# A change to a kernel

A Trainium2 kernel in raw Bass. Each change is traced through the code before it is run; then its result is given, and at the end why.

## The inputs

From the reference program:

~~~python
D_MODEL = 1024
BATCH = 1
SEQ = 512
DEPTH = 2
DEC_BATCH = 8
DEC_SEQ = 8
PAST_LEN = 256
PAGE_SIZE = 128
HEAD_DIM = 64
CONV_K = 4
RMS_EPS = 1e-6
MLP_HIDDEN = 4 * D_MODEL
QUERY_BLOCK = 128
N_AB = (DEPTH + 1) // 2
N_CD = DEPTH // 2
SSM_HEADS = D_MODEL // 64
SSM_HEAD_DIM = 64
SSM_INNER = SSM_HEADS * SSM_HEAD_DIM
SSM_GROUPS = 2
SSM_STATE = 128
SSM_CONV_DIM = SSM_INNER + 2 * SSM_GROUPS * SSM_STATE
SSM_CHUNK = 128
NSA_HEADS = D_MODEL // 64
NSA_KV_HEADS = 2
NSA_REP = NSA_HEADS // NSA_KV_HEADS
NSA_BLOCK = 64
NSA_TOPK = 16
NSA_WINDOW = 512
NSA_CMP_HIDDEN = 256
GDN_HEADS = D_MODEL // 128
GDN_HEAD_DIM = 128
GDN_WIDTH = GDN_HEADS * GDN_HEAD_DIM
GDN_CHUNK = 64
DIL_PATTERNS = ((128, 1), (512, 4), (2048, 16))
DIL_GROUPS = len(DIL_PATTERNS)
DIL_HEADS_PER_GROUP = 8
AB_IN = SSM_INNER + SSM_CONV_DIM + SSM_HEADS + NSA_HEADS * HEAD_DIM + 6 * NSA_KV_HEADS * HEAD_DIM + 3 * NSA_HEADS
AB_MIX = SSM_INNER + NSA_HEADS * HEAD_DIM
NEG = -1e30
~~~

The reference program's inputs, by name, type and shape:

~~~text
x_prompt: float32 [1, 512, 1024]
x_sample: float32 [8, 8, 1024]
cache_ssm_conv: float32 [1, 8, 3, 1536]
state_ssm: float32 [1, 8, 16, 64, 128]
cache_nsa_kv: float32 [1, 20, 128, 4, 2, 64]
cache_nsa_win_kv: float32 [1, 8, 256, 2, 2, 64]
cache_gdn_conv: float32 [1, 8, 3, 3072]
state_gdn: float32 [1, 8, 8, 128, 128]
cache_dil0_kv: float32 [1, 8, 128, 2, 8, 64]
cache_dil1_kv: float32 [1, 8, 256, 2, 8, 64]
cache_dil2_kv: float32 [1, 8, 256, 2, 8, 64]
page_table: int32 [8, 2]
norm_mix_pre: float32 [2, 1024]
norm_mix_post: float32 [2, 1024]
norm_mlp_pre: float32 [2, 1024]
norm_mlp_post: float32 [2, 1024]
mlp_w1: float32 [2, 1024, 4096]
mlp_w2: float32 [2, 4096, 1024]
ab_w_in: float32 [1, 1024, 4416]
ab_w_out: float32 [1, 2048, 1024]
ssm_conv_w: float32 [1, 4, 1536]
ssm_conv_b: float32 [1, 1536]
ssm_dt_bias: float32 [1, 16]
ssm_a_log: float32 [1, 16]
ssm_d: float32 [1, 16]
ssm_norm_w: float32 [1, 1024]
nsa_pe_k: float32 [1, 64, 64]
nsa_pe_v: float32 [1, 64, 64]
nsa_ck_w1: float32 [1, 4096, 256]
nsa_ck_w2: float32 [1, 256, 64]
nsa_cv_w1: float32 [1, 4096, 256]
nsa_cv_w2: float32 [1, 256, 64]
cd_w_in: float32 [1, 1024, 8720]
cd_w_out: float32 [1, 1536, 1024]
gdn_conv_w: float32 [1, 4, 3072]
gdn_dt_bias: float32 [1, 8]
gdn_a_log: float32 [1, 8]
gdn_norm_w: float32 [1, 128]
~~~

## The kernel

This version passes the check below. Parts that the changes do not touch are left out, as marked.

~~~python
from contextlib import ExitStack, contextmanager
import numpy as np
import concourse.bass as bass
from concourse import mybir
F32 = mybir.dt.float32
F32R = mybir.dt.float32r
I32 = mybir.dt.int32
ALU = mybir.AluOpType
ACT = mybir.ActivationFunctionType
AX = mybir.AxisListType
P = 128
D = 1024
KT = D // P
SEQ = 512
NB, NS = 8, 8
TS = NB * NS
NT = SEQ // P
TT = NT + 1
TOK = SEQ + TS
HALF = TOK // 2
TP = TT * P
# ... lines 22 to 63 left out
def stage(nc, *names):
    at = nc.next_id()
    sems = [nc.alloc_semaphore(f"{name}_{at}") for name in names]
    with nc.Block(no_gpsimd_drain=True) as block:
        yield (block, *sems)
    nc.clear_and_free_semaphores(sems)
    nc.all_engine_barrier()
def bc(ap, axis, n):
    u = ap.unsqueeze(axis)
    shape = list(u.shape)
    shape[axis] = n
    return u.to_broadcast(shape)
# ... lines 76 to 80 left out
def plan_chunks(K):
    plan = []
    K.at = {}
    def cols(w, c0, n, units):
# ... lines 85 to 146 left out
    K.chunks = plan
    K.end, K.split_at, K.split_chunks = [], [], []
    done = 0
    for n, (_, _, units, split, _) in enumerate(plan):
# ... lines 151 to 155 left out
    K.hi_sent = K.lo_sent = 0
# ... lines 157 to 160 left out
    K.high_slot, K.high_free, held = [], [], {}
    for i, n in enumerate(K.split_chunks):
        at = i % (HIGHS + 2) if n in wide else i % HIGHS
# ... lines 164 to 171 left out
    at = K.high_slot[i]
    return K.WH[:, at, 0:used] if at < HIGHS else K.WX[:, at - HIGHS, 0:used]
def fill_ring(K, sp, last):
    while K.issued <= min(last, len(K.chunks) - 1):
# ... lines 176 to 178 left out
        kt, cols, _, _, parts = K.chunks[n]
        W = slot(K.WR, n, RING, kt, cols)
# ... lines 181 to 183 left out
def chunk_wait(K, pe, n):
    kt, cols = K.chunks[n][:2]
    pe.wait_ge(K.w_landed[n % RING], landed(K, n))
    return slot(K.WR, n, RING, kt, cols)
def split_high(K, act, last):
    while K.hi_sent < len(K.split_chunks) and K.split_chunks[K.hi_sent] <= last:
        i = K.hi_sent
        n = K.split_chunks[i]
        used = K.chunks[n][0] * K.chunks[n][1]
# ... lines 193 to 197 left out
def split_low(K, pool, last):
    while K.lo_sent < len(K.split_chunks) and K.split_chunks[K.lo_sent] <= last:
        i = K.lo_sent
        n = K.split_chunks[i]
        used = K.chunks[n][0] * K.chunks[n][1]
# ... lines 203 to 206 left out
def split_wait(K, pe, n):
    kt, cols = K.chunks[n][:2]
# ... lines 209 to 213 left out
    act.activation(ss, ss, ACT.Ln, scale=1.0 / n, bias=K.eps[0:ss.shape[0], :]).then_inc(link, 1)
    act.wait_ge(link, 1)
    return act.activation(ss, ss, ACT.Exp, scale=-0.5)
def half_of(b):
    return slice(b * HALF, (b + 1) * HALF)
def first_norm(nc, K, HW):
    XS = K.YT[:, 0:KT, :].rearrange("p k n -> p (k n)").rearrange("p (t d) -> p t d", t=TT)
    table = K.table
    with ExitStack() as ctx:
        SQ = ctx.enter_context(nc.sbuf_tensor("fn_sq", [P, 2, TOK], F32))
        SS = ctx.enter_context(nc.sbuf_tensor("fn_ss", [P, TOK], F32))
        RS = ctx.enter_context(nc.sbuf_tensor("fn_rs", [P, TOK], F32))
# ... lines 226 to 232 left out
            def _(sp):
                sp.wait_ge(K.table_in, 16)
                for b in range(NB):
                    for n in range(PAGES):
                        page = sp.value_load(table[0:1, b * PAGES + n:b * PAGES + n + 1], min_val=0,
                                             max_val=K.n_phys - 1)
                        sp.dma_start(K.past[b, n * PAGE:(n + 1) * PAGE, :],
                                     K.nsa_kv[0].rearrange("n r k g d -> n r (k g d)")[bass.ds(page, 1), :, :]
                                     .rearrange("n r c -> (n r) c")).then_inc(K.past_in, 16)
# ... lines 242 to 308 left out
            def _(pool):
                pool.memset(K.HT[:, :, TOK:TP], 0.0).then_inc(padded, 1)
                pool.wait_ge(padded, 1)
                pool.tensor_copy(K.HH[:, :, TOK:TP], K.HT[:, :, TOK:TP]).then_inc(padded, 1)
                pool.wait_ge(padded, 2)
                pool.tensor_copy(K.HTr[:, :, TOK:TP], K.HT[:, :, TOK:TP]).then_inc(padded, 1)
                split_low(K, pool, 0)
# ... lines 316 to 322 left out
def proj_matmuls(K, pe, W, mode, at, pair):
# ... lines 324 to 331 left out
        rows, n = TILES[at][1], wh.shape[2]
# ... lines 333 to 336 left out
def project(nc, K, name, units, masks=None, sync=None):
# ... lines 338 to 341 left out
    first = K.end[units[0][0] - 1]
    with stage(nc, f"{name}_act", f"{name}_dve") as (block, act_done, dve_done):
        sem = {"act": act_done, "dve": dve_done}
        @block.sync
        def _(sp):
            if sync:
                sync(sp, act_done, dve_done, done_by)
            fill_ring(K, sp, units[-1][0] + RING)
        @block.gpsimd
        def _(pool):
            if masks:
                masks.draw(pool)
            split_low(K, pool, units[-1][0] + 1)
        @block.tensor
        def _(pe):
            for i, (chunk, mode, at, eng, _) in enumerate(units):
                if i == 0 or units[i - 1][0] != chunk:
                    W = split_wait(K, pe, chunk)
                if i >= 4:
                    e = units[i - 4][3]
                    pe.wait_ge(sem[e], done_by[e][i - 3])
                proj_matmuls(K, pe, W, mode, at, i % 4).then_inc(K.mm, 1)
# ... lines 364 to 371 left out
        def _(act):
            evacuate(act, "act")
        @block.vector
        def _(dve):
            if masks:
                masks.build(K, dve)
            evacuate(dve, "dve")
# ... lines 379 to 384 left out
def initialise(nc, K):
    with ExitStack() as ctx:
        def tmp(name, shape, dt=I32):
            return ctx.enter_context(nc.sbuf_tensor(name, shape, dt))
# ... lines 389 to 399 left out
            def _(sp):
                XS = K.YT[:, 0:KT, :].rearrange("p k n -> p (k n)").rearrange("p (t d) -> p t d", t=TT)
                sp.dma_start(XS[:, 0:NT, :], K.x_prompt[0].rearrange("(t p) d -> p t d", p=P)).then_inc(K.x_in, 16)
                sp.dma_start(XS[0:TS, NT, :], K.x_sample.rearrange("b s d -> (b s) d")).then_inc(K.x_in, 16)
                fill_ring(K, sp, RING - 1)
            @block.scalar
            def _(act):
                for i, w in enumerate((K.norm_mix_pre[0], K.norm_mlp_pre[0], K.norm_mix_pre[1], K.norm_mlp_pre[1],
                                       K.norm_mix_post[0], K.norm_mlp_post[0], K.norm_mix_post[1], K.norm_mlp_post[1])):
                    act.dma_start(K.norm_rows[i * KT:(i + 1) * KT, :], w.rearrange("(k p) -> k p", p=P)).then_inc(K.small_in, 16)
                load_conv_rows(act, K, K.conv_rows, K.ssm_conv[0], K.ssm_conv_w[0], K.ssm_conv_b[0], [(0, 0, SCONV)], K.small_in)
                act.dma_start(K.table[:], K.page_table.rearrange("b n -> (b n)").unsqueeze(0)).then_inc(K.table_in, 16)
            @block.gpsimd
            def _(pool):
                pool.memset(K.eps[:], EPS).then_inc(x_zero, 1)
                pool.memset(K.ones[:], 1.0).then_inc(x_zero, 1)
                pool.iota(diff[:], [[1, P]], base=1024, channel_multiplier=-1).then_inc(iota_done, 1)
                pool.iota(fi[:], [[1, P]], base=0, channel_multiplier=0).then_inc(iota_done, 1)
                pool.iota(pi[:], [[0, P]], base=0, channel_multiplier=1).then_inc(iota_done, 1)
                pool.iota(cb[:], [[P, NT], [-HD, NBLK]], base=1 - HD, channel_multiplier=1).then_inc(iota_done, 1)
                pool.iota(selc[:], [[1, TS]], base=0, channel_multiplier=0).then_inc(iota_done, 1)
                pool.iota(step[:], [[0, 1]], base=0, channel_multiplier=1).then_inc(iota_done, 1)
# ... lines 422 to 455 left out
class SampleMasks:
    def __init__(self, nc, ctx, rows, groups):
        self.rows, self.groups = rows, groups
        self.own, self.own2, self.own3 = (ctx.enter_context(nc.sbuf_tensor(f"i{rows}_own{i}", [P, 15, NS], I32)) for i in range(3))
        self.step = ctx.enter_context(nc.sbuf_tensor(f"i{rows}_row", [P, 1], I32))
        self.drawn, self.link = (ctx.enter_context(nc.semaphore(f"{n}{rows}")) for n in ("own_drawn", "own_link"))
# ... lines 462 to 489 left out
class LevelMasks:
    def __init__(self, nc, ctx):
        self.diff, self.xr, self.fi, self.pi, self.t1, self.t2, self.lo = (
            ctx.enter_context(nc.sbuf_tensor(f"l_{n}", [P, P], I32)) for n in ("diff", "xr", "fi", "pi", "t1", "t2", "lo"))
        self.drawn, self.link = (ctx.enter_context(nc.semaphore(n)) for n in ("level_drawn", "level_link"))
# ... lines 495 to 508 left out
class DilatedMasks:
    def __init__(self, nc, ctx):
        def tmp(name, shape):
            return ctx.enter_context(nc.sbuf_tensor(f"j_{name}", shape, I32))
# ... lines 513 to 517 left out
        self.drawn, self.link = (ctx.enter_context(nc.semaphore(n)) for n in ("dil_drawn", "dil_link"))
# ... lines 519 to 559 left out
def load_conv_rows(eng, K, rows, hist_dram, w_dram, b_dram, cols, sem):
    nh = NB * (CONVK - 1)
    for to, at, n in cols:
        eng.dma_start(rows[0:nh, to:to + n], hist_dram[:, :, at:at + n].rearrange("b s c -> (b s) c")).then_inc(sem, 16)
        eng.dma_start(rows[nh:nh + CONVK, to:to + n], w_dram[:, at:at + n]).then_inc(sem, 16)
    if b_dram is not None:
        eng.dma_start(rows[nh + CONVK:nh + CONVK + 1, :], b_dram.unsqueeze(0)).then_inc(sem, 16)
def turn_conv_rows(K, pe, rows, bank, n_ch, n):
# ... lines 568 to 574 stand in the diff
    XW = 2 * (PW + NB * SW)
    XC = work[:, 0:XW].rearrange("p (s n) -> p s n", s=2)
# ... lines 577 to 584 stand in the diff
        @block.gpsimd
        def _(pool):
            for j in range(2):
                pool.memset(XC[:, j, 0:CONVK - 1], 0.0).then_inc(zeroed, 1)
            pool.memset(SX[:, :, TOK:TP], 0.0).then_inc(zeroed, 1)
            split_low(K, pool, last_chunk + 1)
        @block.tensor
        def _(pe):
# ... lines 593 to 601 stand in the diff
        @block.scalar
        def _(act):
            for u in range(n_ch):
                if u % 2 == 0:
                    split_high(K, act, first + u // 2 + 1)
                act.wait_ge(K.mm, before + u + 1)
                if u >= 2:
# ... lines 609 to 621 stand in the diff
            dve.wait_ge(zeroed, 3)
            n = 0
            for u in range(n_ch):
                dve.wait_ge(raw_ready, 4 * (u + 1))
                s = XC[:, u % 2, PW:].rearrange("p (b s) -> p b s", b=NB)
                dve.tensor_copy(keep[:, u, 0:3], XC[:, u % 2, PW - 3:PW])
                dve.tensor_copy(keep[:, u, 3:27].rearrange("p (b s) -> p b s", b=NB), s[:, :, NS:]).then_inc(kept, 1)
                if u >= 2:
                    dve.wait_ge(silu_done, u - 1)
                op = CO[:, u % 2, 0:SEQ]
                os_ = CO[:, u % 2, SEQ:].rearrange("p (b s) -> p b s", b=NB)
                for i in range(CONVK):
                    w = wT[:, u, i:i + 1]
                    xp, xs = XC[:, u % 2, i:i + SEQ], s[:, :, i:i + NS]
                    if i == 0:
                        if bias:
# ... lines 638 to 651 left out
def turn_kept(K, pe, keep, n_ch):
    for c in range(n_ch):
        last = pe.transpose(K.PS[0:27, 5 + c // 4, (c % 4) * P:(c % 4 + 1) * P], keep[:, c, :], K.ident[:])
    return last
def store_conv_state(K, sp, rows, out_p, out_s, cols):
    for to, at, n in cols:
        sp.dma_start(out_p[0, :, at:at + n], rows[0:3, to:to + n]).then_inc(K.state_out, 16)
        sp.dma_start(out_s[:, :, at:at + n].rearrange("b s c -> (b s) c"), rows[3:27, to:to + n]).then_inc(K.state_out, 16)
    K.n_state_out += 2 * len(cols)
# ... lines 661 to 677 left out
def ssm(nc, K, HW):
    NCH = SCONV // P
    with ExitStack() as ctx:
        def sb(name, shape):
            return ctx.enter_context(nc.sbuf_tensor(name, shape, F32))
        SX = sb("s_SX", [P, NCH, TP])
# ... lines 684 to 692 left out
        with ExitStack() as c2:
            keep = c2.enter_context(nc.sbuf_tensor("s_keep", [P, NCH, 27], F32))
            DTT = c2.enter_context(nc.sbuf_tensor("s_DTT", [SH, TP], F32))
            cols = [(0, 0, SCONV)]
# ... lines 697 to 704 left out
                def _(sp):
                    fill_ring(K, sp, K.at["dt"] + RING)
                    sp.wait_ge(kept_out, 3)
                    store_conv_state(K, sp, rows, K.o_ssm_conv_p[0], K.o_ssm_conv_s[0], cols)
                    sp.wait_ge(K.state_out, 16 * K.n_state_out)
                @block.gpsimd
                def _(pool):
                    pool.memset(DTT[:, TOK:TP], 0.0).then_inc(padded, 1)
                    split_low(K, pool, K.at["dt"] + 1)
# ... lines 714 to 766 left out
def ssd_tiles(nc, K, SX, Y, dt, la, dlast, acs, eacs, rowp, h0a):
    with ExitStack() as ctx:
        def sb(name, shape):
            return ctx.enter_context(nc.sbuf_tensor(name, shape, F32))
# ... lines 771 to 779 left out
        used = SX[:, 0:8, :].rearrange("p c n -> p (c n)")
        h0 = [ap.rearrange("p (q n) -> p q n", n=P) for ap in
# ... lines 782 to 784 left out
        with ExitStack() as c2:
# ... lines 786 to 789 left out
            with stage(nc, "tr_done", "x_copied", "ul_ready", "yd_ready", "tok_ready", "cb_done", "cb_masked", "r_done", "r_read",
# ... lines 791 to 800 left out
                def _(sp):
                    for b in range(2):
                        sp.dma_start(h0[b], request_state(K.state_ssm, b)).then_inc(K.h0_in[0], 16)
                    sp.wait_ge(tr_done, TT)
                    sp.wait_ge(diag_done, NT)
                    for b in range(2, NB):
                        sp.dma_start(h0[b], request_state(K.state_ssm, b)).then_inc(K.h0_in[1], 16)
# ... lines 808 to 876 left out
                def _(pool):
                    def gates(t, hq):
# ... lines 879 to 1092 left out
            def _(sp):
                sp.wait_ge(h_new, 1)
                sp.dma_start(K.o_ssm_p[0, 0].rearrange("(q e) p n -> (e p) q n", e=2),
                             Hout.rearrange("p (q n) -> p q n", q=HP)).then_inc(K.state_out, 16)
                for i in range(NB // 2):
                    sp.wait_ge(s_read, GROUPS * (i + 1))
                    for b in (2 * i, 2 * i + 1):
                        sp.dma_start(request_state(K.o_ssm_s, b), h0[b]).then_inc(K.state_out, 16)
                K.n_state_out += NB + 1
def ssm_gate(nc, K, Y, chunk):
    with ExitStack() as ctx:
# ... lines 1104 to 1106 left out
        before = K.end[chunk - 1]
        with stage(nc, "z_silu", "z_used") as (block, z_silu, z_used):
            @block.sync
            def _(sp):
                fill_ring(K, sp, chunk + 3 + RING)
                sp.wait_ge(K.state_out, 16 * K.n_state_out)
            @block.gpsimd
            def _(pool):
                masks.draw(pool)
                split_low(K, pool, chunk + 4)
            @block.tensor
            def _(pe):
                for i, (c, t) in enumerate(units):
                    if t == 0:
                        W = split_wait(K, pe, chunk + c)
                    if i >= 4:
                        pe.wait_ge(z_silu, i - 3)
                    proj_matmuls(K, pe, W, "N", t, i % 4).then_inc(K.mm, 1)
            @block.scalar
            def _(act):
                for i, (c, t) in enumerate(units):
                    if t == 0:
                        split_high(K, act, chunk + c + 1)
                    n = TILES[t][1]
                    act.wait_ge(K.mm, before + i + 1)
                    if i >= 2:
                        act.wait_ge(z_used, i - 1)
                    act.activation(SZ[0:n, i % 2, :], K.PS[0:n, 2 * (i % 4), 0:QW], ACT.Silu).then_inc(z_silu, 1)
            @block.vector
            def _(dve):
                masks.build(K, dve)
                for i, (c, t) in enumerate(units):
                    n = TILES[t][1]
                    y = Y[0:n, t, c * QW:(c + 1) * QW]
                    dve.wait_ge(z_silu, i + 1)
                    dve.tensor_tensor(y, y, SZ[0:n, i % 2, :], ALU.mult).then_inc(z_used, 1)
def ssm_norm(nc, K, Y):
    with ExitStack() as ctx:
        SQ = ctx.enter_context(nc.sbuf_tensor("n_sq", [P, D], F32))
        ss = ctx.enter_context(nc.sbuf_tensor("n_ss", [P, TT], F32))
        nw = ctx.enter_context(nc.sbuf_tensor("n_w", [P, KT], F32))
# ... lines 1148 to 1150 left out
            def _(act):
                act.dma_start(nw[:], K.ssm_norm_w[0].rearrange("(k p) -> p k", p=P),
                              allow_slow_non_contiguous=True).then_inc(nw_in, 16)
                for t in range(TT):
                    if t:
                        act.wait_ge(sq_done, t)
                    act.activation(SQ[:], Y[:, t, :], ACT.Square, accum_out=ss[:, t:t + 1]).then_inc(sq_done, 1)
                inv_rms(act, K, ss[:], D, sq_done, TT, rs_link).then_inc(rs_done, 1)
# ... lines 1159 to 1258 left out
    work = K.HF[:].rearrange("p k n -> p (k n)")
# ... lines 1260 to 1263 left out
    S = work[:, 1024:1536].rearrange("p (t h n) -> p t h n", t=NT, h=NH)
# ... lines 1265 to 1272 left out
        def _(sp):
            fill_ring(K, sp, chunk + 7 + RING)
        @block.scalar
        def _(act):
            def hidden(kv):
                act.wait_ge(K.mm, K.end[chunk + 4 * kv + 3])
                act.activation(HSr[:, kv, :], K.PS[0:R, 2 + kv, 0:QW], ACT.Silu).then_inc(hid_silu, 1)
            hidden(0)
            act.wait_ge(s_ready, 1)
            act.activation(flat, flat, ACT.Exp, scale=SCALE).then_inc(exp_done, 1)
            hidden(1)
# ... lines 1284 to 1402 left out
    rows = K.HF[:].rearrange("p k n -> p (k n)")[:, 1024 * b:1024 * (b + 1)] if b < 5 else \
# ... lines 1404 to 1412 left out
    N = len(units)
# ... lines 1414 to 1583 left out
    cols = (slice(NK + SBLK, FULL), slice(0, NK))
# ... lines 1585 to 1602 left out
            def _(pool):
                split_low(K, pool, K.at["mix", 0] + 1)
# ... lines 1605 to 1751 left out
def chain_rms(K, act, C, b, n):
    rs = K.PS[:, C.bank + b, 0:HALF]
    act.wait_ge(C.ones, n)
    act.activation(rs, rs, ACT.Ln, scale=1.0 / D, bias=K.eps[:]).then_inc(C.link, 1)
    act.wait_ge(C.link, n)
    act.activation(rs, rs, ACT.Exp, scale=-0.5).then_inc(C.rs, 1)
def chain_rms_both(K, act, C):
    rs = [K.PS[:, C.bank + b, 0:HALF] for b in range(2)]
    for b in range(2):
        act.wait_ge(C.ones, 2 + b)
        act.activation(rs[b], rs[b], ACT.Ln, scale=1.0 / D, bias=K.eps[:]).then_inc(C.link, 1)
    act.wait_ge(C.link, 3)
    for b in range(2):
        act.activation(rs[b], rs[b], ACT.Exp, scale=-0.5).then_inc(C.rs, 1)
def chain_x(K, dve, C, b, ks, n=None):
# ... lines 1767 to 1809 left out
def half_product(K, pe, out, wh, wl, c, b, C=None):
# ... lines 1811 to 1833 left out
def layer_tail(nc, K, layer, parts):
# ... lines 1835 to 1838 left out
    before = K.end[mix - 1]
# ... lines 1840 to 1843 left out
    def up_at(r, j):
        first = K.end[up0 + 2 * order.index((True, r)) - 1]
# ... lines 1846 to 1848 left out
    with ExitStack() as ctx:
        def sb(name, shape, dt=F32):
# ... lines 1851 to 1854 left out
        K.WX = sb("WX", [P, 2, KT * CW], F32R)
        AH, ACC = high_low("AH", [P, NA, TOK])
        SQ1 = sb("SQ1", [P, 2, 2, HALF])
        K.SS1, K.SS2 = sb("SS1", [P, 2, HALF]), sb("SS2", [P, 2, HALF])
        K.SQ2 = sb("SQ2", [P, 4, HALF])
# ... lines 1860 to 1866 left out
        with stage(nc, "a_high", "a_low", "x_back", "relu_done", "sq_done", "high_done", "low_done", "acc_done", "z_out",
# ... lines 1868 to 1891 left out
            def _(pe):
# ... lines 1893 to 1905 left out
                for q in range(3):
                    for c in range(NC):
                        W = split_wait(K, pe, mix + q * NC + c)
# ... lines 1909 to 1917 left out
                for b in range(2):
                    for c in range(NC):
                        W = split_wait(K, pe, mix + 3 * NC + c)
# ... lines 1921 to 2237 left out
def gdn(nc, K):
    with ExitStack() as ctx:
        def sb(name, shape):
            return ctx.enter_context(nc.sbuf_tensor(name, shape, F32))
        C = Ctx()
        C.beta, C.gcum, C.dl, C.beg, C.g = (sb(f"g_{n}", [P, TT, GH]) for n in ("beta", "gc", "dl", "beg", "g"))
        C.nw = sb("g_nw", [P, 1])
        HW = sb("g_HW", [P, 2, 12, NB * (CONVK - 1) + CONVK])
        rows = K.X[:, 0:1536]
        gdn_scalars(nc, K, K.at["ba"], C, HW)
        high = K.YT[:, 8:16, :].rearrange("p k n -> p (k n)")
        HH = GH // 2
        for p in range(2):
            with ExitStack() as c2:
                SX = c2.enter_context(nc.sbuf_tensor(f"g_SX{p}", [P, 3 * HH, TP], F32))
# ... lines 2253 to 2260 stand in the diff
                    for q in range(HH // 2):
                        gdn_pair(nc, K, C, SX, (high[:, 0:8 * TP].rearrange("p (s n) -> p s n", s=8), big[:]), S, q, HH * p)
                gdn_norm(nc, K, C, SX, high, HH, HH * p)
def gdn_scalars(nc, K, chunk, C, HW):
    U = TT * GH
    with ExitStack() as ctx:
        def sb(name, shape):
            return ctx.enter_context(nc.sbuf_tensor(name, shape, F32))
# ... lines 2269 to 2271 left out
        BAT = sb("h_BAT", [2 * GH, TP])
        masks = LevelMasks(nc, ctx)
        rows = [K.X[:, 1536 * p:1536 * (p + 1)] for p in range(2)]
        n_rows = NB * (CONVK - 1) + CONVK
        gf, gcf, dlf, bef, betaf = (x[:].rearrange("p t h -> p (t h)") for x in (C.g, C.gcum, C.dl, C.beg, C.beta))
        with stage(nc, "rows_in", "conv_in", "conv_turned", "padded", "ba_out", "ba_turned", "exp_in", "exp_out", "g_ready", "cum_mm",
# ... lines 2278 to 2280 left out
            def _(sp):
                fill_ring(K, sp, chunk + RING)
                sp.wait_ge(K.x_in, 48)
                for p in range(2):
                    load_conv_rows(sp, K, rows[p], K.gdn_conv[0], K.gdn_conv_w[0], None, gdn_cols(p), conv_in)
            @block.gpsimd
            def _(pool):
                pool.memset(BAT[:, TOK:TP], 0.0).then_inc(padded, 1)
                masks.draw(pool)
                split_low(K, pool, chunk + 1)
# ... lines 2291 to 2328 left out
            def _(dve):
# ... lines 2330 to 2338 left out
                do(dve.tensor_tensor(C.g[:], C.g[:], bc(rowp[:, 0, :], 1, TT), ALU.mult))
                dve.tensor_scalar(gf, gf, -1.0, None, ALU.mult).then_inc(g_ready, 1)
                dve.wait_ge(conv_turned, 1)
                for p in range(2):
                    dve.tensor_copy(HW[:, p].rearrange("p c n -> p (c n)"), K.PS[:, 5 + p, 0:12 * n_rows])
                dve.wait_ge(cum_mm, 1)
                do(dve.tensor_copy(gcf, K.PS[:, 3, 0:U]))
# ... lines 2346 to 2412 stand in the diff
    last_pair = 2 * pair + 2 == GH // 2
    B = []
    for a in range(2):
        b = Ctx()
# ... lines 2417 to 2423 stand in the diff
        b.S = S[:, heads[a], :]
        b.S0 = K.X[:, 1536 + D * a:1536 + D * (a + 1)].rearrange("p (b n) -> p b n", b=NB)
        h = heads[a]
        b.q, b.k, b.v = SX[:, h, :], SX[:, 4 + h, :], SX[:, 8 + h, :]
        b.kdec, b.vb, b.w, b.qg, b.O = b.k, b.v, b.LT, b.DT, b.q
        b.h = h_base + h
        b.bank = 4 * a
        b.A = K.PSF[:, 2048 * a:2048 * a + TP]
        b.Bp = K.PSF[:, 2048 * a + 1024:2048 * a + 1024 + TP]
        B.append(b)
    def t5(ap):
        return ap.rearrange("p (t n) -> p t n", n=P)
    def tile_(ap, t):
        return ap[:, t * P:(t + 1) * P]
    KS = range(1, LEVELS)
    pe_steps = (["R", "BR", "kk", "qk", "ktok", "vtok", "turnT"]
                + [x for k in KS for x in ([("X", k), ("TX", k), ("TXT", k)] if k < LEVELS - 1 else [("X", k), ("TXT", k)])]
# ... lines 2441 to 2450 stand in the diff
            block, pe0, pe1, act0, act1, dve0, dve1, pool0, pool1, s0_in, dve_link):
        pes, acts, dves, pools = (pe0, pe1), (act0, act1), (dve0, dve1), (pool0, pool1)
        @block.sync
        def _(sp):
            if pair:
                sp.wait_ge(K.state_out, 16 * K.n_state_out)
            for b in B:
                sp.dma_start(b.S0, K.state_gdn[0, :, b.h].rearrange("b k v -> k b v")).then_inc(s0_in, 16)
            for a, b in enumerate(B):
                sp.wait_ge(dves[a], DV[("S", NT - 1)])
                sp.dma_start(K.o_gdn_p[0, 0, b.h], b.S).then_inc(K.state_out, 16)
            for a, b in enumerate(B):
                sp.wait_ge(dves[a], DV["S0"])
                sp.dma_start(K.o_gdn_s[0, :, b.h].rearrange("b k v -> k b v"), b.S0).then_inc(K.state_out, 16)
# ... lines 2465 to 2475 stand in the diff
                    pool.wait_ge(dves[a], DV["LT"])
                    if k > 1:
                        pool.wait_ge(pes[a], PE[("X", k - 1)])
                    pool.tensor_tensor(t5(b.AL), t5(b.LT), bc(K.LV[:, k, :], 1, TT), ALU.mult).then_inc(pools[a], 1)
            for a, b in enumerate(B):
                pool.wait_ge(dves[a], DV["QKD"])
                pool.tensor_tensor(b.qg, b.q, b.E, ALU.mult).then_inc(pools[a], 1)
            if not last_pair:
                for a, b in enumerate(B):
                    pool.wait_ge(pes[a], PE["svn"])
                    pool.tensor_tensor(t5(b.UG), K.U5, bc(C.g[:, :, b.h + 2], 2, P), ALU.mult)
                    pool.tensor_tensor(t5(b.IB), bc(K.ident[:], 1, TT), bc(C.beta[:, :, b.h + 2], 2, P), ALU.mult)
        @block.scalar
        def _(act):
            for a, b in enumerate(B):
                act.wait_ge(dves[a], DV["DT"])
                act.activation(b.E, b.A, ACT.Exp).then_inc(acts[a], 1)
                act.activation(b.DT, b.DT, ACT.Exp).then_inc(acts[a], 1)
            for a, b in enumerate(B):
                act.wait_ge(pes[a], PE["vtok"])
                for t in range(TT):
                    last = act.mul(tile_(b.vb, t), tile_(b.Bp, t), C.beta[:, t, b.h:b.h + 1])
                last.then_inc(acts[a], 1)
            for a, b in enumerate(B):
                act.wait_ge(pes[a], PE["turnT"])
                act.copy(b.TM, b.A).then_inc(acts[a], 1)
            for k in KS:
                for a, b in enumerate(B):
                    n = TP if k < 3 else SEQ
                    act.wait_ge(pes[a], PE[("X", k)])
# ... lines 2506 to 2511 left out
            for t in range(NT):
                for a, b in enumerate(B):
                    act.wait_ge(pes[a], PE[("vn", t)])
                    act.copy(tile_(b.TM, t), tile_(b.A, t)).then_inc(acts[a], 1)
            o = 1536
            for a, b in enumerate(B):
                f = K.PSF[:, 2048 * a + o:2048 * a + o + 512]
                act.wait_ge(pes[a], PE["svn"])
                act.copy(b.TM[:, SEQ:TOK], f[:, 256 + TS:256 + 2 * TS]).then_inc(acts[a], 1)
            for a, b in enumerate(B):
                f = K.PSF[:, 2048 * a + o:2048 * a + o + 512]
                act.wait_ge(pes[a], PE["svt"])
                act.copy(b.VN4, K.PS[0:TS, b.bank + 1, 0:P]).then_inc(acts[a], 1)
            for a, b in enumerate(B):
                f = K.PSF[:, 2048 * a + o:2048 * a + o + 512]
                act.wait_ge(pes[a], PE["so"])
                act.wait_ge(pools[a], PO["qg"])
                act.copy(b.O[:, 0:SEQ], b.Bp[:, 0:SEQ])
                act.copy(b.O[:, SEQ:TOK], f[:, 256:256 + TS]).then_inc(acts[a], 1)
# ... lines 2531 to 2539 stand in the diff
                dve.tensor_tensor(t5(b.DT), t5(b.DT), K.NM5, ALU.add).then_inc(dves[a], 1)
            for a, b in enumerate(B):
                dve.wait_ge(acts[a], AC["DT"])
                dve.wait_ge(pes[a], PE["BR"])
                dve.tensor_tensor(b.LT, b.Bp, b.DT, ALU.mult).then_inc(dves[a], 1)
                dve.wait_ge(dves[a], DV["LT1"])
                dve.wait_ge(pes[a], PE["kk"])
                dve.tensor_tensor(b.LT, b.LT, b.A, ALU.mult).then_inc(dves[a], 1)
            for a, b in enumerate(B):
                dve.wait_ge(pes[a], PE["qk"])
                dve.tensor_tensor(b.QKD, b.Bp, b.DT, ALU.mult).then_inc(dves[a], 1)
            for a, b in enumerate(B):
                dve.wait_ge(pools[a], PO["L0"])
                dve.tensor_tensor(t5(b.TT), bc(K.ident[:], 1, TT), t5(b.TT), ALU.subtract).then_inc(dves[a], 1)
# ... lines 2554 to 2581 left out
            for a, b in enumerate(B):
                dve.wait_ge(pes[a], PE["ss"])
                dve.tensor_tensor(b.S0, b.S0, K.PSF[:, 2048 * a:2048 * a + NB * P].rearrange("p (b n) -> p b n", b=NB),
                                  ALU.add).then_inc(dves[a], 1)
        @block.tensor
        def _(pe):
            def wide(a, out, lhs, rhs):
                pe.matmul(out[:, 0:SEQ], lhs, rhs[:, 0:SEQ], start=True, stop=True)
                return pe.matmul(out[:, SEQ:TP], lhs, rhs[:, SEQ:TP], start=True, stop=True)
            def tiles(out, lhs, rhs, n=TT):
                for t in range(n):
                    last = pe.matmul(tile_(out, t), tile_(lhs, t), tile_(rhs, t), start=True, stop=True)
                return last
            def turn(out, src):
                for t in range(TT):
# ... lines 2597 to 2607 stand in the diff
                tiles(b.A, b.k, b.k).then_inc(pes[a], 1)
            for a, b in enumerate(B):
                pe.wait_ge(dves[a], DV["LT1"])
                tiles(b.Bp, b.k, b.q).then_inc(pes[a], 1)
            for a, b in enumerate(B):
                pe.wait_ge(dves[a], DV["LT"])
                turn(b.A, b.k).then_inc(pes[a], 1)
                pe.wait_ge(dves[a], DV["QKD"])
                turn(b.Bp, b.v).then_inc(pes[a], 1)
            for a, b in enumerate(B):
                pe.wait_ge(dves[a], DV["tok"])
                turn(b.A, b.TT).then_inc(pes[a], 1)
            for k in KS:
# ... lines 2621 to 2683 left out
def dilated(nc, K):
    HP = DH // 2
    with ExitStack() as ctx:
        def sb(name, shape):
            return ctx.enter_context(nc.sbuf_tensor(name, shape, F32))
        K.MS = sb("MS", [P, OLD])
        K.HM = sb("HM", [P, 2])
# ... lines 2691 to 2702 left out
        KST = spare[:, 0:2 * DW].rearrange("p (s n) -> p s n", s=2)
# ... lines 2704 to 2713 left out
def dilated_keys(nc, K, chunk, KD, KST):
    units = [(c, t) for c in range(2 * DG) for t in range(TT)]
    before = K.end[chunk - 1]
    KS = KST.rearrange("p s (e n) -> p (s e) n", e=2)
    with stage(nc, "k_rows", "turned", "k_copied") as (block, k_rows, turned, k_copied):
# ... lines 2719 to 2730 left out
        def _(sp):
            for i, (c, t) in enumerate(units):
                if t == 0:
                    fill_ring(K, sp, chunk + c - 1 + RING)
                sp.wait_ge(k_rows, i + 1)
                for dst, p0, n in stores[i]:
                    sp.dma_start(dst, KS[p0:p0 + n, i % 4, :]).then_inc(K.keys_out[i % 4], 16)
                    K.n_keys_out[i % 4] += 1
            fill_ring(K, sp, chunk + 2 * DG - 1 + RING)
        @block.gpsimd
        def _(pool):
            split_low(K, pool, chunk + 2 * DG)
        @block.tensor
        def _(pe):
# ... lines 2745 to 2752 left out
            for i, (c, t) in enumerate(units):
                if t == 0:
                    W = split_wait(K, pe, chunk + c)
# ... lines 2756 to 2775 left out
        def _(dve):
            for i, (c, t) in enumerate(units):
                n = TILES[t][1]
                dve.wait_ge(turned, i + 1)
                dve.tensor_copy(KD[:, 2 * c:2 * c + 2, t * P:t * P + n],
                                K.PS[:, 6 + i % 2, 0:QW].rearrange("p (h n) -> p h n", h=2)[:, :, 0:n]).then_inc(k_copied, 1)
def dilated_prompt_heads(nc, K, q_tiles, KD, V, spare):
    HP = DH // 2
    units = [(hp, i) for hp in range(HP) for i in range(NT)]
    N = len(units)
    work = K.HT[:].rearrange("p k n -> p (k n)")
# ... lines 2787 to 2790 left out
    with ExitStack() as ctx:
        nm = ctx.enter_context(nc.sbuf_tensor("f_nm", [P, 3, 2], F32))
        sm = ctx.enter_context(nc.sbuf_tensor("f_sm", [P, 3, 2], F32))
# ... lines 2794 to 2932 left out
def dilated_sample(nc, K, q_tiles, KD, V, spare):
# ... lines 2934 to 2942 left out
    with ExitStack() as ctx:
        mx = ctx.enter_context(nc.sbuf_tensor("v_mx", [P, 2], F32))
        sm = ctx.enter_context(nc.sbuf_tensor("v_sm", [P, 2], F32))
# ... lines 2946 to 3110 left out
def build(nc, K, upto=99):
    with ExitStack() as ctx:
        def sb(name, shape, dt=F32):
# ... lines 3114 to 3116 left out
        K.n_phys = K.nsa_kv.shape[1]
        K.PS = ctx.enter_context(nc.psum_tensor("PS", [P, 8, 512], F32))
        K.PSF = K.PS[:].rearrange("p b n -> p (b n)")
# ... lines 3120 to 3122 left out
        K.X = sb("X", [P, KT * TP])
        K.XT = K.X[:].rearrange("p (k n) -> p k n", k=KT)
        K.HF, K.HH = sb2("HH", [P, KT, TP])
        K.HT, K.HTr = sb2("HT", [P, KT, TP])
        K.YT, K.YTr = sb2("YT", [P, 16, TP])
        K.WR, K.WRr = sb2("WR", [P, RING, KT * CW])
        K.WH = sb("WH", [P, HIGHS, KT * CW], F32R)
        K.eps = sb("eps", [P, 1])
        K.normT = sb("normT", [P, 8, KT])
        K.ident, K.ones, K.B8, K.CM = (sb(n, [P, P]) for n in ("ident", "ones", "B8", "CM"))
        UN = sb("UN", [P, 2 * TT * P])
        K.U5, K.NM5 = (UN[:, i * TT * P:(i + 1) * TT * P].rearrange("p (t n) -> p t n", t=TT) for i in range(2))
        K.MJ = UN[:]
        K.CV, K.CN = sb("CV", [P, NT, NBLK]), sb("CN", [P, NT, NBLK])
        K.R8, K.SELH = sb("R8", [8, P]), sb("SELH", [P, NH])
        K.SELC, K.SELT = sb("SELC", [P, NB, TS]), sb("SELT", [P, NB])
        K.MO = sb("MO", [P, 3, 15, NS])
        K.w_landed = [sem(f"w_landed{i}") for i in range(RING)]
        K.x_in, K.small_in, K.past_in, K.kept, K.state_out, K.weights_in = (
            sem(n) for n in ("x_in", "small_in", "past_in", "kept", "state_out", "weights_in"))
        K.n_weights_in = 0
        K.mm, K.hi, K.lo = (sem(n) for n in ("mm", "hi", "lo"))
        K.keys_out = [sem(f"keys_out{i}") for i in range(4)]
        K.request_in = sem("request_in")
        K.h0_in = [sem(f"h0_in{i}") for i in range(2)]
        K.rows_in, K.mlp_in, K.gates_in = sem("rows_in"), sem("nsa_mlp_in"), sem("gates_in")
        K.old_keys, K.old_values = ([sem(f"old_{n}{i}") for i in range(3)] for n in ("keys", "values"))
        K.n_state_out, K.n_keys_out = 0, [0] * 4
        K.issued = 0
        plan_chunks(K)
        K.x_mid = nc.dram_tensor("x_mid", (P, KT, TOK), F32).ap()
        K.table = sb("table", [1, NB * PAGES], I32)
        K.table_in = sem("table_in")
        YTF = K.YT[:].rearrange("p k n -> p (k n)")
        K.conv_rows, K.norm_rows = YTF[:, KT * TP:KT * TP + SCONV], YTF[0:8 * KT, KT * TP + SCONV:KT * TP + SCONV + P]
# ... lines 3158 to 3171 left out
            def _(sp):
                sp.wait_ge(K.kept, 64)
                sp.wait_ge(K.past_in, 16 * NB * PAGES)
                sp.wait_ge(K.state_out, 16 * K.n_state_out)
                for i in range(4):
                    sp.wait_ge(K.keys_out[i], 16 * K.n_keys_out[i])
                for n in range(K.issued - RING, K.issued):
                    sp.wait_ge(K.w_landed[n % RING], landed(K, n))
# ... lines 3180 to 3203 left out
    for name, shape in _OUTS:
        o[name] = nc.dram_tensor(f"out_{name}", shape, F32, kind="ExternalOutput").ap()
    K = Ctx()
# ... lines 3207 to 3210 left out
     K.gdn_dt_bias, K.gdn_a_log, K.gdn_norm_w) = (i[n] for n in _INS)
    K.dil = (d0, d1, d2)
# ... lines 3213 to 3215 left out
    K.o_dil_p, K.o_dil_s = (p0, p1, p2), (s0, s1, s2)
    K.past = nc.dram_tensor("past_rows", (NB, PAST, 4 * 2 * HD), F32).ap()
    K.gate_rows = nc.dram_tensor("gate_rows", (TS, 3 * NH), F32).ap()
# ... lines 3219 to 3221 left out
~~~

## The check

Each version is built for the chip and then run in the instruction-level simulator with its race detector on. The run must end, and the outputs must be finite and agree with the reference within bounds. A version can fail by a data race, a semaphore race, a deadlock, NaN or inf, wrong values, a read of memory that it has not written, or a refusal by the build. The simulator fills memory that was never written with NaN and refuses most reads of bytes that still belong to an earlier tile.

## Change 1, to the kernel above

~~~diff
--- before.py
+++ after.py
@@ -568,7 +568,7 @@
     for c in range(n_ch):
         last = pe.transpose(K.PS[:, bank, c * n:(c + 1) * n], rows[0:n, c * P:(c + 1) * P], K.ident[0:n, 0:n])
     return last
-def project_conv(nc, K, name, first, n_ch, HW, bias, SX, keep, work):
+def project_conv(nc, K, name, first, n_ch, HW, bias, SX, keep, work, RS=None):
     NHIST = NB * (CONVK - 1)
     wT = HW[:, :, NHIST:]
     PW, SW = CONVK - 1 + SEQ, CONVK - 1 + NS
@@ -577,8 +577,10 @@
     CO = work[:, XW:XW + 2 * TOK].rearrange("p (s n) -> p s n", s=2)
     before = K.end[first - 1] if first else 0
     last_chunk = first + n_ch // 2 - 1
+    n_sums, pairs = (0, 4) if RS is None else (RS.shape[1], 3)
     with stage(nc, f"{name}_raw", f"{name}_kept", f"{name}_tap", f"{name}_conv",
-               f"{name}_silu", f"{name}_zero") as (block, raw_ready, kept, tap, conv_done, silu_done, zeroed):
+               f"{name}_silu", f"{name}_zero", f"{name}_squared", f"{name}_summed", f"{name}_kept_sum") as (
+            block, raw_ready, kept, tap, conv_done, silu_done, zeroed, squared, summed, sum_kept):
         @block.sync
         def _(sp):
             fill_ring(K, sp, last_chunk + RING)
@@ -593,9 +595,16 @@
             for u in range(n_ch):
                 if u % 2 == 0:
                     W = split_wait(K, pe, first + u // 2)
-                if u >= 4:
-                    pe.wait_ge(raw_ready, 4 * (u - 3))
-                proj_matmuls(K, pe, W, "T", u % 2, u % 4).then_inc(K.mm, 1)
+                if u >= pairs:
+                    pe.wait_ge(raw_ready, 4 * (u - pairs + 1))
+                proj_matmuls(K, pe, W, "T", u % 2, u % pairs).then_inc(K.mm, 1)
+                if 0 <= u - 3 < n_sums:
+                    i = u - 3
+                    pe.wait_ge(squared, i + 1)
+                    if i:
+                        pe.wait_ge(sum_kept, i)
+                    pe.matmul(K.PS[:, 6, :], K.ones[:], RS[:, i, 0:SEQ], start=True, stop=True)
+                    pe.matmul(K.PS[:, 7, 0:TS], K.ones[:], RS[:, i, SEQ:TOK], start=True, stop=True).then_inc(summed, 1)
         def silu(act, u):
             act.wait_ge(conv_done, u + 1)
             act.activation(SX[:, u, 0:TOK], CO[:, u % 2, :], ACT.Silu).then_inc(silu_done, 1)
@@ -609,13 +618,20 @@
                     act.wait_ge(conv_done, u - 1)
                     act.wait_ge(kept, u - 1)
                 s = XC[:, u % 2, PW:].rearrange("p (b s) -> p b s", b=NB)
-                b = 2 * (u % 4)
+                b = 2 * (u % pairs)
                 act.copy(XC[:, u % 2, CONVK - 1:CONVK - 1 + HALF], K.PS[:, b, 0:HALF]).then_inc(raw_ready, 1)
                 act.copy(XC[:, u % 2, CONVK - 1 + HALF:PW], K.PS[:, b + 1, 0:SEQ - HALF]).then_inc(raw_ready, 1)
                 act.copy(s[:, :, CONVK - 1:], K.PS[:, b + 1, SEQ - HALF:HALF].rearrange("p (b s) -> p b s", b=NB)).then_inc(raw_ready, 1)
                 act.copy(s[:, :, 0:CONVK - 1], HW[:, u, 0:NHIST].rearrange("p (b s) -> p b s", b=NB)).then_inc(raw_ready, 1)
                 if u >= 1:
                     silu(act, u - 1)
+                if 0 <= u - 1 < n_sums:
+                    act.wait_ge(silu_done, u)
+                    act.activation(RS[:, u - 1, :], SX[:, u - 1, 0:TOK], ACT.Square).then_inc(squared, 1)
+                if 0 <= u - 4 < n_sums:
+                    act.wait_ge(summed, u - 3)
+                    act.copy(RS[:, u - 4, 0:SEQ], K.PS[:, 6, :])
+                    act.copy(RS[:, u - 4, SEQ:TOK], K.PS[:, 7, 0:TS]).then_inc(sum_kept, 1)
             silu(act, n_ch - 1)
         @block.vector
         def _(dve):
@@ -2253,8 +2269,9 @@
                 cols = gdn_cols(p)
                 with ExitStack() as c3:
                     keep = c3.enter_context(nc.sbuf_tensor(f"g_keep{p}", [P, 12, 27], F32))
-                    project_conv(nc, K, f"gconv{p}", K.at["gconv"] + 6 * p, 12, HW[:, p], False, SX, keep, high)
-                    gdn_l2norm(nc, K, SX, high, 2 * HH, HH, (keep, rows, cols))
+                    RS = c3.enter_context(nc.sbuf_tensor(f"g_RS{p}", [P, 2 * HH, TOK], F32))
+                    project_conv(nc, K, f"gconv{p}", K.at["gconv"] + 6 * p, 12, HW[:, p], False, SX, keep, high, RS)
+                    gdn_l2norm(nc, K, SX, RS, HH, keep, rows, cols, C, gates_and_betas(high), HH * p)
                 with ExitStack() as c3:
                     big = c3.enter_context(nc.sbuf_tensor(f"k_big{p}", [P, 8, TP], F32))
                     S = c3.enter_context(nc.sbuf_tensor(f"k_S{p}", [P, HH, P], F32))
@@ -2346,67 +2363,75 @@
                 dve.tensor_tensor(dlf, K.PS[:, 4, 0:U], gcf, ALU.subtract).then_inc(cum_out, 1)
                 dve.wait_ge(exp_out, 5)
                 dve.tensor_tensor(bef, betaf, eg[:], ALU.mult)
-def norm_over_partitions(nc, K, tiles, high, scale, apply, conv=None):
-    N = len(tiles)
-    RS = high[:, 0:N * TOK].rearrange("p (s n) -> p s n", s=N)
-    with stage(nc, "squared", "summed", "logged", "rs_ready", "used", "kept_turned", "kept_out") as (
-            block, squared, summed, logged, rs_ready, used, kept_turned, kept_out):
-        if conv:
-            keep, rows, cols = conv
-            @block.sync
-            def _(sp):
-                sp.wait_ge(kept_out, 3)
-                store_conv_state(K, sp, rows, K.o_gdn_conv_p[0], K.o_gdn_conv_s[0], cols)
-        else:
-            @block.sync
-            def _(sp):
-                sp.wait_ge(K.state_out, 16 * K.n_state_out)
+def gates_and_betas(high):
+    return [(high[:, (7 - 7 * a) * TP:(8 - 7 * a) * TP], high[:, (5 - 4 * a) * TP:(6 - 4 * a) * TP]) for a in range(2)]
+def gdn_l2norm(nc, K, SX, RS, n_q, keep, rows, cols, C, first, h0):
+    N = RS.shape[1]
+    with stage(nc, "logged", "rs_ready", "used", "kept_turned", "kept_out") as (
+            block, logged, rs_ready, used, kept_turned, kept_out):
+        @block.sync
+        def _(sp):
+            sp.wait_ge(kept_out, 3)
+            store_conv_state(K, sp, rows, K.o_gdn_conv_p[0], K.o_gdn_conv_s[0], cols)
         @block.tensor
         def _(pe):
-            if conv:
-                turn_kept(K, pe, keep, 12).then_inc(kept_turned, 1)
-            for i in range(N):
-                pe.wait_ge(squared, i + 1)
-                if i == 4:
-                    pe.wait_ge(logged, 2)
-                c = i % 4
-                pe.matmul(K.PS[:, c, :], K.ones[:], RS[:, i, 0:SEQ], start=True, stop=True)
-                pe.matmul(K.PS[:, 4, c * TS:(c + 1) * TS], K.ones[:], RS[:, i, SEQ:TOK], start=True, stop=True).then_inc(summed, 1)
+            turn_kept(K, pe, keep, 12).then_inc(kept_turned, 1)
+        @block.gpsimd
+        def _(pool):
+            for a, (gates, betas) in enumerate(first):
+                g, b = (ap.rearrange("p (t n) -> p t n", n=P) for ap in (gates, betas))
+                pool.tensor_tensor(g, K.U5, bc(C.g[:, :, h0 + a], 2, P), ALU.mult)
+                pool.tensor_tensor(b, bc(K.ident[:], 1, TT), bc(C.beta[:, :, h0 + a], 2, P), ALU.mult)
         @block.scalar
         def _(act):
-            for b in range(0, N, 4):
-                for i in range(b, b + 4):
-                    act.activation(RS[:, i, :], tiles[i], ACT.Square).then_inc(squared, 1)
-                act.wait_ge(summed, b + 4)
-                act.activation(RS[:, b:b + 4, 0:SEQ], K.PS[:, 0:4, :], ACT.Ln, scale=scale, bias=K.eps[:]).then_inc(logged, 1)
-                act.activation(RS[:, b:b + 4, SEQ:TOK], K.PS[:, 4, 0:4 * TS].rearrange("p (s n) -> p s n", s=4), ACT.Ln,
-                               scale=scale, bias=K.eps[:]).then_inc(logged, 1)
             for i in range(0, N, 2):
-                act.wait_ge(logged, 2 * (i // 4 + 1))
+                act.activation(RS[:, i:i + 2, :], RS[:, i:i + 2, :], ACT.Ln, scale=1.0, bias=K.eps[:]).then_inc(logged, 1)
+            for i in range(0, N, 2):
+                act.wait_ge(logged, i // 2 + 1)
                 act.activation(RS[:, i:i + 2, :], RS[:, i:i + 2, :], ACT.Exp, scale=-0.5).then_inc(rs_ready, 1)
         @block.vector
         def _(dve):
-            if conv:
-                dve.wait_ge(kept_turned, 1)
-                for i in range(3):
-                    dve.tensor_copy(rows[0:27, 512 * i:512 * (i + 1)], K.PS[0:27, 5 + i, :]).then_inc(kept_out, 1)
+            dve.wait_ge(kept_turned, 1)
+            for i in range(3):
+                dve.tensor_copy(rows[0:27, 512 * i:512 * (i + 1)], K.PS[0:27, 5 + i, :]).then_inc(kept_out, 1)
             for i in range(N):
+                x = SX[:, i, 0:TOK]
                 dve.wait_ge(rs_ready, i // 2 + 1)
-                apply(dve, i, RS[:, i, :]).then_inc(used, 1)
-def gdn_l2norm(nc, K, SX, high, n, n_q, conv):
-    tiles = [SX[:, i, 0:TOK] for i in range(n)]
-    norm_over_partitions(nc, K, tiles, high, 1.0, lambda dve, i, rs: dve.scalar_tensor_tensor(
-        tiles[i], tiles[i], P ** -0.5 if i < n_q else 1.0, rs, ALU.mult, ALU.mult), conv)
-def gdn_norm(nc, K, C, SX, high, n, h0):
-    tiles = [SX[:, i, 0:TOK] for i in range(n)]
-    with ExitStack() as ctx:
-        link = ctx.enter_context(nc.semaphore(f"norm_link{h0}"))
-        def apply(dve, i, rs):
-            dve.tensor_tensor(tiles[i], tiles[i], rs, ALU.mult).then_inc(link, 1)
-            dve.wait_ge(link, i + 1)
-            y = K.YT[:, h0 + i, 0:TOK]
-            return dve.scalar_tensor_tensor(y, tiles[i], C.nw[:, 0:1], y, ALU.mult, ALU.mult)
-        norm_over_partitions(nc, K, tiles, high, 1.0 / P, apply)
+                dve.scalar_tensor_tensor(x, x, P ** -0.5 if i < n_q else 1.0, RS[:, i, :], ALU.mult, ALU.mult).then_inc(used, 1)
+def gdn_norm(nc, K, C, SX, high, N, h0):
+    tiles = [SX[:, i, 0:TOK] for i in range(N)]
+    ys = [K.YT[:, h0 + i, 0:TOK] for i in range(N)]
+    RS = high[:, 0:N * TOK].rearrange("p (s n) -> p s n", s=N)
+    with stage(nc, "squared", "summed", "logged", "rs_ready", "gated", "used") as (
+            block, squared, summed, logged, rs_ready, gated, used):
+        @block.sync
+        def _(sp):
+            sp.wait_ge(K.state_out, 16 * K.n_state_out)
+        @block.tensor
+        def _(pe):
+            for i in range(N):
+                pe.wait_ge(squared, i + 1)
+                pe.matmul(K.PS[:, i, :], K.ones[:], RS[:, i, 0:SEQ], start=True, stop=True)
+                pe.matmul(K.PS[:, 4, i * TS:(i + 1) * TS], K.ones[:], RS[:, i, SEQ:TOK], start=True, stop=True).then_inc(summed, 1)
+        @block.scalar
+        def _(act):
+            for i in range(N):
+                act.activation(RS[:, i, :], tiles[i], ACT.Square).then_inc(squared, 1)
+            act.wait_ge(summed, N)
+            act.activation(RS[:, :, 0:SEQ], K.PS[:, 0:N, :], ACT.Ln, scale=1.0 / P, bias=K.eps[:])
+            act.activation(RS[:, :, SEQ:TOK], K.PS[:, 4, 0:N * TS].rearrange("p (s n) -> p s n", s=N), ACT.Ln,
+                           scale=1.0 / P, bias=K.eps[:]).then_inc(logged, 1)
+            act.wait_ge(logged, 1)
+            for i in range(N):
+                act.activation(RS[:, i, :], RS[:, i, :], ACT.Exp, scale=-0.5).then_inc(rs_ready, 1)
+        @block.vector
+        def _(dve):
+            for i in range(N):
+                dve.scalar_tensor_tensor(ys[i], tiles[i], C.nw[:, 0:1], ys[i], ALU.mult, ALU.mult).then_inc(gated, 1)
+            for i in range(N):
+                dve.wait_ge(gated, i + 1)
+                dve.wait_ge(rs_ready, i + 1)
+                dve.tensor_tensor(ys[i], ys[i], RS[:, i, :], ALU.mult).then_inc(used, 1)
 LEVELS = 7
 def gdn_pair(nc, K, C, SX, bigs, S, pair, h_base):
     heads = (2 * pair, 2 * pair + 1)
@@ -2417,7 +2442,7 @@
         b.big = big = bigs[a]
         tiles = [big[:, i, :] for i in range(8)]
         b.XS, b.AL, b.TM, b.E, b.DT, b.LT, b.QKD, b.TT = tiles
-        b.UG, b.IB = b.TT, b.LT
+        b.UG, b.IB = (b.TT, b.LT) if pair else gates_and_betas(bigs[0].rearrange("p s n -> p (s n)"))[a]
         b.VNm = big[0:TS, 0:2, :].rearrange("p s n -> p (s n)")[:, 0:NB * P].rearrange("p (b n) -> p b n", b=NB)
         b.VN4 = big[0:TS, 0:2, :].rearrange("p s n -> p (s n)")[:, NB * P:(NB + 1) * P]
         b.kbg = K.X[:, 3584 + TP * a:3584 + TP * (a + 1)]
@@ -2441,10 +2466,10 @@
                 + ["w"] + [x for t in range(NT) for x in (("vn", t), ("s", t))] + ["svn", "svt", "so", "ss"])
     act_steps = (["E", "DT", "vb", "TM"] + [("XS", k) for k in KS] + ["w"] + [("VN", t) for t in range(NT)]
                  + ["VT", "VN4", "O"])
-    dve_steps = (([] if pair else ["IB"]) + ["DT", "LT1", "LT", "QKD", "TT0", "tok"]
+    dve_steps = (["DT", "LT1", "LT", "QKD", "TT0", "tok"]
                  + [x for k in KS for x in ([("TM", k), ("TT", k)] if k < LEVELS - 1 else [("TT", k)])]
                  + [("S", t) for t in range(NT)] + ["VNm", "S0"])
-    pool_steps = ([] if pair else ["UG"]) + ["L0"] + [("AL", k) for k in KS] + ["qg"]
+    pool_steps = ["L0"] + [("AL", k) for k in KS] + ["qg"]
     at = [{s: i + 1 for i, s in enumerate(steps)} for steps in (pe_steps, act_steps, dve_steps, pool_steps)]
     PE, AC, DV, PO = at
     with stage(nc, "pe_0", "pe_1", "act_0", "act_1", "dve_0", "dve_1", "pool_0", "pool_1", "s0_in", "dve_link") as (
@@ -2465,11 +2490,9 @@
             K.n_state_out += 4
         @block.gpsimd
         def _(pool):
-            if pair == 0:
-                for a, b in enumerate(B):
-                    pool.tensor_tensor(t5(b.UG), K.U5, bc(C.g[:, :, b.h], 2, P), ALU.mult).then_inc(pools[a], 1)
             for a, b in enumerate(B):
                 pool.wait_ge(dves[a], DV["LT"])
+                pool.wait_ge(pes[1], PE["BR"])
                 pool.tensor_tensor(t5(b.TT), t5(b.LT), bc(K.LV[:, 0, :], 1, TT), ALU.mult).then_inc(pools[a], 1)
             for k in KS:
                 for a, b in enumerate(B):
@@ -2531,9 +2554,6 @@
         @block.vector
         def _(dve):
             do = Chain(dve, dve_link)
-            if pair == 0:
-                for a, b in enumerate(B):
-                    dve.tensor_tensor(t5(b.IB), bc(K.ident[:], 1, TT), bc(C.beta[:, :, b.h], 2, P), ALU.mult).then_inc(dves[a], 1)
             for a, b in enumerate(B):
                 dve.wait_ge(pes[a], PE["R"])
                 do(dve.tensor_tensor(t5(b.DT), t5(b.A), bc(C.gcum[:, :, b.h], 2, P), ALU.subtract))
@@ -2597,11 +2617,7 @@
                     last = pe.transpose(tile_(out, t), tile_(src, t), K.ident[:])
                 return last
             for a, b in enumerate(B):
-                if pair == 0:
-                    pe.wait_ge(pools[a], PO["UG"])
                 wide(a, b.A, K.ones[:], b.UG).then_inc(pes[a], 1)
-                if pair == 0:
-                    pe.wait_ge(dves[a], DV["IB"])
                 wide(a, b.Bp, K.ones[:], b.IB).then_inc(pes[a], 1)
             for a, b in enumerate(B):
                 pe.wait_ge(acts[a], AC["E"])
~~~

### Trace

1. The hunks in order.
 - `project_conv` header: new `RS=None`; `n_sums, pairs` become (0, 4) or (8, 3); semaphores `squared`, `summed`, `sum_kept`.
 - PE loop: projection units rotate over `pairs` bank pairs; sum matmuls go into PSUM banks 6 and 7.
 - ACT loop: bank index `2 * (u % pairs)`, a Square into `RS`, and a copy of the sums back into `RS`.
 - `gdn`: `RS` [128, 8, 576] allocated in `c3`; new arguments for `gdn_l2norm`.
 - `norm_over_partitions` is split: `gates_and_betas(high)`, `gdn_l2norm` with a Pool block writing four tiles of `high`, and a rewritten `gdn_norm`.
 - `gdn_pair`: in pair 0 `b.UG, b.IB` come from `gates_and_betas`; steps "IB" and "UG" are dropped; their Pool and DVE producers and PE waits are removed; Pool gains `pool.wait_ge(pes[1], PE["BR"])`.

2. Space. `RS` is 8*576*4 = 18432 bytes and `keep` is 12*27*4 = 1296, in all 19728. The next `c3` scope holds `big` 20480 plus `S` 2048 = 22528 under the same `SX`. The peak already present is higher, so this addition fits.

3. Can the sum pipeline in `project_conv` deadlock? PE at u=3 has issued projection 3, then waits `squared` >= 1. ACT squares index 0 in its trip u=1, which needs `K.mm` for unit 1, already issued. At u=4, PE waits `squared` >= 2 (ACT trip 2) and `sum_kept` >= 1. ACT gives that in trip 4 after `summed` >= 1, and trip 4 needs the projection of unit 4, issued before the wait. At u=10, i=7: `squared` >= 8 comes from ACT trip 8, `sum_kept` >= 7 from trip 10, whose projection is issued. Trip 11 waits `summed` >= 8, given at PE trip 10. No cycle.

4. Banks and `RS` bytes. With pairs=3 the projections use banks 0 to 5 and the sums use 6 and 7. `raw_ready` at u=3 must reach 4*(3-3+1) = 4, so unit 0 is out of banks 0 and 1. Each sum matmul has start=True, and PE waits `sum_kept` i before overwriting banks 6 and 7. The first copy, out of bank 6, carries no increment; the second does. The Trainium skill's PSUM page states that ScalarE's queue is strict FIFO, and both copies sit on it. ACT overwrites `RS[:, u-4]` only after `summed`, so PE has read it. The sum matmuls add nothing to `K.mm`, so `before + u + 1` still counts. The SSM caller passes no `RS` and keeps 4 pairs.

5. `gdn_l2norm`. PE uses banks 5 to 7 for `turn_kept` after the stage boundary. ACT runs Ln on two rows at a time, each with its own `logged` increment, and Exp waits `i // 2 + 1`. DVE waits `rs_ready` >= i//2+1, at i=7 four of four. Pool writes only SBUF. `high` was the conv workspace, whose first 1206+1152 = 2358 elements were in use in the previous stage, and the stage ends in a barrier. Pool therefore writes free bytes.

6. `gdn_norm`. The products with `C.nw` are written to `ys[i]` with `gated`, and the last multiply waits `gated` i+1 and `rs_ready` i+1. Squares go to `RS` in `high`, offsets 0 to 2304. Banks 0 to 3 hold the sums for N=4, and bank 4 holds four groups of 64 columns. The order squared, summed, logged, rs_ready is complete. This closes.

7. Where do the prefetched gates lie? `gates_and_betas` gives for a=0: `high[:, 7*TP:8*TP]` and `high[:, 5*TP:6*TP]`. For a=1: `high[:, 0:TP]` and `high[:, TP:2*TP]`. In pair 0 `bigs[0]` is `high`, so a=0 names its own `TT` and `LT`, while a=1 names tiles 0 and 1 of a=0, which are B[0]'s `XS` and `AL`.

8. Start of pair 0. PE reads all four tiles for "R" and "BR" after the barrier, so dropping the waits on "UG" and "IB" is sound. Are the tiles overwritten too early? DVE writes B[0].LT only after `pe.wait` on `PE["BR"]` of a=0. Pool writes B[0].TT after `DV["LT"]`, and now also after `pes[1]` >= 2. Pool's `AL` writes follow that wait on the same queue. B[0].XS is written by ACT after `PE[("X", k)]`, later in PE's order. The start closes.

9. End of pair 0. `last_pair = 2 * pair + 2 == GH // 2` compares 2 with 4, so `not last_pair` holds and the unchanged Pool lines run: `pool.wait_ge(pes[a], PE["svn"])`, then writes of `t5(b.UG)` and `t5(b.IB)` for `b.h + 2`. For a=0 these are `TT` and `LT` of `high`, as pair 1 expects. For a=1 `b.UG` and `b.IB` are now `high` tiles 0 and 1, elements 0 to 639 and 640 to 1279.

10. Are those bytes idle at that time? `b.VNm` and `b.VN4` of a=0 are `big[0:TS, 0:2, :]` flattened, with `VNm` at elements 0 to 1023 and `VN4` at 1024 to 1151, on partitions 0 to 63. `VN4` lies inside tile 1, which Pool's a=1 write of `IB` covers on all 128 partitions. ACT writes it with `act.copy(b.VN4, K.PS[0:TS, b.bank + 1, 0:P])`.

11. Does anything order the two writes? Pool waits `pes[0]` and `pes[1]` >= svn, then writes; its earlier waits on `dves` are all for steps no later than "QKD". ACT first runs the loop copying `b.TM[:, SEQ:TOK]`, which waits `pes[a]` >= svn for both a=0 and a=1, and only then copies `VN4` for a=0. So the `VN4` write always comes after `pes[1]` reaches svn, and that event cannot carry its completion to Pool. In the other direction, the two Pool writes have no `then_inc` and nothing follows them in Pool's block, so no engine can wait on them within the stage. The hidden lines of PE and DVE cannot wait on an increment that does not exist. The writes are unordered on every schedule.

12. The same holds for PE's later use of `VN4` and `VNm` of a=0: a Pool write over them damages the sample state. Could another name save pair 1? There `b.UG, b.IB = (b.TT, b.LT)` for a=1 means tiles 7 and 5 of `big`. Pair 0's Pool wrote tiles 0 and 1 of `high` instead, so pair 1's head a=1 would read pair 0's leftover `TT` and `LT`. That would also give wrong values, without depending on timing.

13. Weighing. Steps 2 to 6 and 8 close. Two faults share one cause: the pair 0 alias of a=1 is also used for the prefetch. The wrong gates reach pair 1 in a later stage. The unordered Pool write against ACT's `VN4` stands within pair 0 of the first half, and the race detector meets it earlier. The forecast is a data race in `high` during the first `gdn_pair`, with wrong values behind it.

Verdict before the run: it fails with a data race (chance of passing: 3 in 100).

### Result

The version failed with a data race.

~~~text
RaceCondition: Single-core race (core 0)
WRITE(YT) without proper synchronization with prior op WRITE(YT) which is Pool instruction #294, but this WRITE is only synchronized with Pool instructions through #290.
Prior Instruction I-16007 :  PL TensorTensor out=[dt.float32@YT_set+5760:[[10240, 128], [1, 640]]] in=[dt.float32@ident_set:[[128, 128], [0, 5], [1, 128]], dt.float32@g_beta_set+3:[[40, 128], [8, 5], [0, 128]]] op=AluOpType.mult 
Current Instruction I-16091 : ACT TensorCopy wait:S[pe_0_15942]>=35 out=[dt.float32@YT_set+6144:[[10240, 64], [1, 128]]] in=[dt.float32@PS_set+512:[[4096, 64], [1, 128]]]  update:S[act_0_15942]++1
~~~

## Trying a fix

Steps 9 to 11 found this: Pool #294 writes pair 0's `b.IB` for a=1 at 5120+640=5760, using `g_beta` head 3; ACT writes `VN4` at 5120+1024=6144 after `pe_0` reaches 35, `svt`. The prefetch must target pair 1's own `b.TT` and `b.LT`.

~~~diff
--- before.py
+++ after.py
@@ -2507,6 +2507,6 @@
                 for a, b in enumerate(B):
                     pool.wait_ge(pes[a], PE["svn"])
-                    pool.tensor_tensor(t5(b.UG), K.U5, bc(C.g[:, :, b.h + 2], 2, P), ALU.mult)
-                    pool.tensor_tensor(t5(b.IB), bc(K.ident[:], 1, TT), bc(C.beta[:, :, b.h + 2], 2, P), ALU.mult)
+                    pool.tensor_tensor(t5(b.TT), K.U5, bc(C.g[:, :, b.h + 2], 2, P), ALU.mult)
+                    pool.tensor_tensor(t5(b.LT), bc(K.ident[:], 1, TT), bc(C.beta[:, :, b.h + 2], 2, P), ALU.mult)
         @block.scalar
         def _(act):
~~~

The prefetch for a=1 moves back to tiles 7 and 5 of `bigs[1]`, idle after `svn` as in the passing kernel and read there by pair 1. `VN4` in `high` then has no Pool writer beside it. Pair 0 still reads its early gates, and no count or space changes. The remaining risk is a second fault in the new sum pipeline or at the start of pair 0, where the waits recount cleanly over the printed lines. Chance of passing: 90 in 100.

The patched version passed the check.

The run confirms that with the prefetch in `b.TT` and `b.LT` no race is left and the outputs agree; the patched version was not run on a chip. The patch cures the fault. It moves two writes, adds no wait and gives up no part of the change: pair 0 still reads its gates from `gates_and_betas`. Its two lines were tested only together.

## Why change 1 failed

The deciding rule, from the code and the Trainium skill's architecture page: engines synchronize only through semaphores, so writes by two engines to the same bytes need a semaphore path between them. Before the change `b.UG` and `b.IB` were each head's own `TT` and `LT` in both pairs, so the prefetch never met `VN4`.

A chip would be harmed: ACT and Pool write those bytes unordered, and pair 1's a=1 would read stale tiles on any schedule (not run).

The trace in hindsight. Step 11 decided it, on step 10's overlap. Step 8 misquotes one line: DVE's wait before it writes `b.LT` is `dve.wait_ge(pes[a], PE["BR"])`, not a `pe.wait`; its conclusion stands.

Step 4 is the weakest: it takes a strict FIFO queue to cover the first copy's completion, and speaks of the SSM caller, whose line is left out. Step 8 partly rests on left-out PE and ACT lines. The patched version keeps those lines and passed, which settles both for the simulator only.

Step 12's first sentence, on PE's later use of `VN4` and `VNm`, rests on left-out PE lines. Its second fault, pair 1's a=1 reading leftover `TT` and `LT`, follows from the printed lines but was not run alone. The patched version does not have it, since the same two lines put the prefetch where pair 1 reads.

To carry over. When a buffer alias is made conditional for the first iteration, check every later write through that name, above all a prefetch for the next iteration: which bytes it now hits, who else uses them then, and where the next iteration reads.
